# A change to a kernel

A Trainium2 kernel in raw Bass for eight cores. Each change is traced through the code before it is run; then its result is given, and at the end why.

## The inputs

From the reference program:

~~~python
D_MODEL = 1024
BATCH = 4
SEQ = 8192
DEPTH = 1
MLA_HEADS = 8
MLA_Q_LORA = 256
MLA_KV_LORA = 128
MLA_NOPE = 64
MLA_ROPE = 32
MLA_V = 64
SWA_HEADS = 8
SWA_KV_HEADS = 2
SWA_HEAD_DIM = 64
WINDOW = 128
BLOCK = 128
REL_BUCKETS = 32
REL_MAX_DIST = 128
ROPE_THETA = 10000.0
EPS = 1e-6
MLA_WIDTH = MLA_HEADS * MLA_V
SWA_WIDTH = SWA_HEADS * SWA_HEAD_DIM
MIX_WIDTH = MLA_WIDTH + SWA_WIDTH
IN_SPLITS = (MLA_Q_LORA, MLA_KV_LORA, MLA_ROPE,
             SWA_HEADS * SWA_HEAD_DIM, SWA_KV_HEADS * SWA_HEAD_DIM, SWA_KV_HEADS * SWA_HEAD_DIM,
             MIX_WIDTH)
IN_WIDTH = sum(IN_SPLITS)
def setup_inputs(seed: int = 0) -> dict:
    key = jax.random.key(seed)
    ks = jax.random.split(key, 16)
    f32 = jnp.float32
    x = jax.random.normal(ks[0], (BATCH, SEQ, D_MODEL), f32)
    offset = jax.random.randint(ks[1], (BATCH, 1), 0, 1024, dtype=jnp.int32)
    positions = (offset + jnp.arange(SEQ, dtype=jnp.int32)[None, :]).astype(jnp.int32)
    norm_gain = 1.0 + 0.05 * jax.random.normal(ks[2], (DEPTH, D_MODEL), f32)
    w_in = jax.random.normal(ks[3], (DEPTH, D_MODEL, IN_WIDTH), f32) * D_MODEL ** -0.5
    q_a_norm = 1.0 + 0.05 * jax.random.normal(ks[4], (DEPTH, MLA_Q_LORA), f32)
    w_q_b = jax.random.normal(ks[5], (DEPTH, MLA_Q_LORA, MLA_HEADS * (MLA_NOPE + MLA_ROPE)), f32) * MLA_Q_LORA ** -0.5
    kv_a_norm = 1.0 + 0.05 * jax.random.normal(ks[6], (DEPTH, MLA_KV_LORA), f32)
    w_kv_b = jax.random.normal(ks[7], (DEPTH, MLA_KV_LORA, MLA_HEADS * (MLA_NOPE + MLA_V)), f32) * MLA_KV_LORA ** -0.5
    sinks = jax.random.normal(ks[8], (DEPTH, SWA_HEADS), f32)
    rel_bias = 0.5 * jax.random.normal(ks[9], (REL_BUCKETS, SWA_HEADS), f32)
    w_out = jax.random.normal(ks[10], (DEPTH, MIX_WIDTH, D_MODEL), f32) * MIX_WIDTH ** -0.5
    final_norm = 1.0 + 0.05 * jax.random.normal(ks[11], (D_MODEL,), f32)
    return {"x": x, "positions": positions, "norm_gain": norm_gain, "w_in": w_in,
            "q_a_norm": q_a_norm, "w_q_b": w_q_b, "kv_a_norm": kv_a_norm, "w_kv_b": w_kv_b,
            "sinks": sinks, "rel_bias": rel_bias, "w_out": w_out, "final_norm": final_norm}
~~~

## The kernel

This version passes the check below. Parts that the changes do not touch are left out, as marked.

~~~python
import math
from contextlib import ExitStack
import numpy as np
import concourse.bass as bass
import concourse.mybir as mybir
from concourse.bass_utils import run_bass_kernel_spmd
F32 = mybir.dt.float32
BF16 = mybir.dt.bfloat16
I32 = mybir.dt.int32
AF = mybir.ActivationFunctionType
ALU = mybir.AluOpType
D_MODEL = 1024
# ... lines 13 to 17 left out
SBUF_END = 229376
# ... lines 19 to 25 left out
    def wait_ge(self, sem, v):
        if v > self.passed.get(sem.name, 0):
            self.passed[sem.name] = v
            self.e.wait_ge(sem, v)
def t5_thresholds():
    n = np.arange(0, 512)
    nf = np.maximum(n, 1).astype(np.float32)
    large = 16 + (np.log(nf / np.float32(16)) / np.float32(math.log(128 / 16)) * np.float32(16)).astype(np.int32)
    large = np.minimum(large, 31)
    b = np.where(n < 16, n, large)
    return [int(np.min(n[b >= k])) for k in range(1, 32)]
def step_plan(NSL):
    NT = 2 * NSL
    out = []
    seq = [0]
    def put(t, *entry):
        seq[0] += 1
        out.append((t, seq[0], entry))
    put(-60, "sq", 0, 0), put(-60, "sq", 0, 1), put(-60, "sq", 0, 2), put(-60, "sq", 0, 3)
    put(-40, "ss", 0), put(-39, "rs", 0)
    for kc in range(8):
# ... lines 47 to 49 left out
    base0 = 0.0
    for j in range(NSL + 1):
        a, o = 2 * j, 2 * j + 1
        groups = []
        if j < NSL:
            base = [("kv", a), ("kr", a), ("ks", a)]
# ... lines 56 to 58 left out
            for h in range(8):
# ... lines 60 to 62 left out
                if h in (3, 5, 7):
                    base += [("qs", j, h // 2)]
            costs = [{"kvss": 1, "qss": 2, "qh": 2}.get(b[0], 8) for b in base]
            tot, acc = sum(costs), 0
            for b, c in zip(base, costs):
                groups.append((acc / tot, b, c))
                acc += c
            if a + 2 < NT:
# ... lines 71 to 78 stand in the diff
            for n in range(8):
                f0 = 0.04 + 0.90 * n / 8
                groups.append((f0, ("sc", j - 1, n // 2, n % 2, 0), 1))
                groups.append((f0 + 0.02, ("sc", j - 1, n // 2, n % 2, 1), 1))
                groups.append((f0 + 0.13, ("pv", j - 1, n // 2, n % 2), 2))
        groups.sort(key=lambda g: g[0])
        L = sum(g[2] for g in groups)
        acc = base0
# ... lines 87 to 91 left out
        for b, t in done.items():
            if b[0] == "kvss":
                put(t + 8, "kvn", b[1])
            elif b[0] == "qss":
                put(t + 8, "qn", b[1])
            elif b[0] == "gate":
                put(t + 9, "sg", b[1], b[2])
            elif b[0] == "pv":
                put(t + 3, "yr", b[1], b[2], b[3])
                put(t + 10, "y", b[1], b[2], b[3])
            elif b[0] == "ss":
                put(t + 1, "rs", b[1])
# ... lines 104 to 111 stand in the diff
                put(base0 + (0.60 + 0.04 * k) * L, "sq", o + 2, k)
            t0 = max(base0 + 0.74 * L, done[("ss", a + 2)] + 9)
            for kc in range(8):
                put(t0 + 3 * kc, "h", a + 2, kc)
            t0 = max(t0 + 25, done[("ss", o + 2)] + 9)
            for kc in range(8):
                put(t0 + 3 * kc, "h", o + 2, kc)
        base0 = acc
# ... lines 120 to 127 left out
    for pos, en in enumerate(plan):
        if en[0] in GROUPS:
# ... lines 130 to 144 left out
def build(S):
    NSL = S // 1024
    NT = 2 * NSL
    TO = NSL * 512
    NB = max(1, NT // 4)
    SCALE = float((64 + 32) ** -0.5)
    nc = bass.Bass("TRN2", target_bir_lowering=False)
    def din(name, shape, dt=F32):
# ... lines 153 to 165 stand in the diff
    w3g_in = din("w3g", [128, 8 * 1024])
# ... lines 167 to 174 stand in the diff
    g_dram = nc.dram_tensor("g_spill", [NSL, 128, 8, 512], BF16, kind="Internal").ap()
    kr_dram = nc.dram_tensor("kr_spill", [32, S], BF16, kind="Internal").ap()
    tab_dram = nc.dram_tensor("tab_spill", [NT, 64, 512], F32, kind="Internal").ap()
    uid = [0]
    def SB(name, shape, dt, off):
        assert off % 32 == 0, (name, off)
        nb = int(np.prod(shape[1:])) * (2 if dt == BF16 else 4)
        assert SBUF_BASE <= off and off + nb <= SBUF_END, (name, off, nb)
        uid[0] += 1
        return nc.alloc_sbuf_tensor_at("%s_%d" % (name, uid[0]), list(shape), dt, offset=off)
    class Arena:
# ... lines 186 to 188 left out
        def get(self, name, shape, dt):
            nb = int(np.prod(shape[1:])) * (2 if dt == BF16 else 4)
            nb = (nb + 31) // 32 * 32
            t = SB(name, shape, dt, self.p)
            self.p += nb
            assert self.p <= self.end, (name, self.p, self.end)
            return t
    with ExitStack() as st:
        PSX = [st.enter_context(nc.psum_tensor("psx%d" % i, [128, 1024], F32)) for i in range(4)]
        def bank(i):
            return PSX[i // 2][:, (i % 2) * 512:(i % 2) * 512 + 512]
# ... lines 200 to 215 stand in the diff
        WKV = ca.get("wkv", [128, 1024], BF16)
        KVN = ca.get("kvn", [128, S], BF16)
        A0 = ca.p
        XT = [ca.get("xt%d" % i, [128, 8, 512], F32) for i in range(2)]
# ... lines 220 to 222 left out
        WA = ca.get("wa", [128, 8, 448], BF16)
        W2 = ca.get("w2", [128, 8, 256], BF16)
        WQ = ca.get("wq", [128, 2, 1024], BF16)
        B0 = ca.p
        W3Q = ca.get("w3q", [128, 8, 512], BF16)
        W3G = ca.get("w3g", [128, 8, 1024], BF16)
# ... lines 229 to 235 stand in the diff
        EB = ca.get("eb", [128, 2, 8, 128], F32)
        tmp_off = ca.p
# ... lines 238 to 240 left out
        GT = [ca.get("gt%d" % i, [128, 512], F32) for i in range(2)]
        YS = ca.get("ys", [128, 4, 128], BF16)
        RS = ca.get("rs", [128, 512], F32)
        TABO = ca.get("tabo", [128, 512], F32)
        TABX = ca.get("tabx", [128, 512], F32)
        T2 = ca.get("t2", [32, 512], F32)
        SQ2 = ca.get("sq2", [128, 2, 512], BF16)
        RS2 = ca.get("rs2", [128, 512], F32)
# ... lines 249 to 251 left out
        POSF = ta.get("posf", [128, 512], F32)
        ANG = ta.get("ang", [128, 512], F32)
        KI = ta.get("ki", [128, 512], I32)
        KF = ta.get("kf", [128, 512], F32)
        COS = ta.get("cos", [128, 512], F32)
        SIN = ta.get("sin", [128, 512], F32)
# ... lines 258 to 272 stand in the diff
        pa = Arena(A0, B0)
        KT = [pa.get("kt%d" % i, [128, S], BF16) for i in range(2)]
        VP = pa.get("vp", [128, S // 128, 3, 64], BF16)
        PT = [pa.get("pt%d" % i, [128, 2, 512], BF16) for i in range(3)]
        QR = [pa.get("qr%d" % i, [128, 2, 512], BF16) for i in range(4)]
        pb = Arena(B0, SBUF_END)
        YT = pb.get("yt", [128, 4, TO], BF16)
        WO = pb.get("wo", [128, 8, 1024], BF16)
# ... lines 281 to 285 left out
        JNK = pb.get("jnk", [128, 1024], BF16)
        RC = pb.get("rc", [128, 512], F32)
        s_cin = sem("const_loaded")
        s_const = sem("pool_const_made")
        s_wa = sem("wa_loaded")
        s_w2 = sem("w2_loaded")
        s_w3q = sem("w3q_loaded")
        s_w3g = sem("w3g_loaded")
# ... lines 294 to 300 stand in the diff
        s_tabo = sem("own_table_loaded")
        s_tabx = sem("other_table_loaded")
        s_esk = sem("exp_sinks_made")
        s_gqs = sem("query_gain_made")
# ... lines 305 to 310 stand in the diff
        s_rs = sem("rs_made")
        s_h = sem("h_piece_made")
# ... lines 313 to 317 left out
        s_vs1 = sem("vs_ones_set")
# ... lines 319 to 327 left out
        s_vp1 = sem("vp_ones_made")
        s_ql = [sem("q%d_loaded" % i) for i in range(4)]
        s_gl = [sem("g%d_loaded" % i) for i in range(2)]
        s_xo = [sem("xo%d_loaded" % i) for i in range(2)]
# ... lines 332 to 348 left out
        for en in plan:
# ... lines 350 to 357 left out
        for en in plan:
# ... lines 359 to 362 left out
        def bank_of(*en):
            return bank(where[en][0])
        def filled(*en):
            return gi[en] + 1
# ... lines 367 to 413 left out
        ff, of = {}, {}
# ... lines 415 to 426 left out
        def op_read(b, hf):
            return of[("op", b // 4, b % 4, hf)] + 1
# ... lines 429 to 446 stand in the diff
                    e.dma_start(out=tab_dram[4 * b + g, 0:32, :], in_=COS[32 * g:32 * g + 32, :]).then_inc(s_tabst[b], 16)
                    e.dma_start(out=tab_dram[4 * b + g, 32:64, :], in_=SIN[32 * g:32 * g + 32, :]).then_inc(s_tabst[b], 16)
# ... lines 449 to 462 left out
            for en in plan:
                k = en[0]
                if k == "h" and en[2] == 7 and en[1] + 2 < NT:
                    n = en[1] + 2
                    q.wait_ge(s_h, hidx[en] + 1)
                    e.dma_start(out=XT[n % 2][:].rearrange("p k t -> p (k t)"), in_=xt_in[n]).then_inc(s_x[n % 2], 16)
# ... lines 469 to 538 left out
        def pe_prog(e):
# ... lines 540 to 546 left out
            for en in plan:
# ... lines 548 to 601 left out
                elif k == "pv":
# ... lines 603 to 606 left out
                    q.wait_ge(s_vs1, 3 if j < 2 else 4)
                    for t in range(2):
# ... lines 609 to 618 stand in the diff
            def filler(en):
                if en[0] != "op":
                    b = bank(6 + ff[en] % 2) if en[1] < 3 else bank(7)
                    q.wait_ge(s_fr, ff[en] - (1 if en[1] < 3 else 0))
                if en[0] == "kn":
                    p, t = en[1], en[2]
                    q.wait_ge(s_wkv, 16)
                    e.matmul(b, lhsT=WKV[:, 128 * p:128 * p + 128], rhs=KVN[:, t * 512:(t + 1) * 512], start=True, stop=True).then_inc(s_ff, 1)
# ... lines 627 to 633 left out
                else:
# ... lines 635 to 638 left out
                    if j < NSL - 1:
                        q.wait_ge(s_rr, of[en[:4]])
                        q.wait_ge(s_fr, ff[("v", 2, NT - 1)] + 1)
# ... lines 642 to 667 left out
            for k in range(NS):
# ... lines 669 to 676 left out
                q.wait_ge(s_vp1, 2)
# ... lines 678 to 689 left out
        def act_prog(e):
            q = Eng(e)
            def sins(b):
# ... lines 693 to 712 stand in the diff
                    n = en[1]
                    q.wait_ge(s_fill, filled("ss", n))
                    if n >= 1:
                        q.wait_ge(s_h, 8 * n)
                    e.activation(out=RS[:], in_=bank_of("ss", n), func=AF.Ln, bias=EPSC[:, 0:1], scale=1.0 / D_MODEL).then_inc(free_sem("ss", n), 1)
                    q.wait_ge(free_sem("ss", n), freed("ss", n))
                    e.activation(out=RS[:], in_=RS[:], func=AF.Exp, scale=-0.5).then_inc(s_rs, 1)
                elif k == "rope":
                    sins(en[1])
                elif k in ("kv", "ql"):
                    i = en[2] if k == "ql" else 0
                    q.wait_ge(s_fill, filled(*en))
                    c = sq2cnt[en]
                    prev = [p_ for p_ in gi if p_[0] in ("kvss", "qss") and gi[p_] < gi[en]]
                    if prev:
                        q.wait_ge(s_fill, filled(*prev[-1]))
                    e.activation(out=SQ2[:, i, :], in_=bank_of(*en), func=AF.Square).then_inc(s_sq2, 1)
                elif k in ("kvss", "qss"):
                    r = rs2idx[en]
                    q.wait_ge(s_fill, filled(*en))
# ... lines 733 to 736 left out
                    e.activation(out=RS2[:], in_=bank_of(*en), func=AF.Ln, bias=EPSC[:, 0:1], scale=1.0 / (128 if k == "kvss" else 256)).then_inc(free_sem(*en), 1)
                    q.wait_ge(free_sem(*en), freed(*en))
                    e.activation(out=RS2[:], in_=RS2[:], func=AF.Exp, scale=-0.5).then_inc(s_rs2, 1)
# ... lines 740 to 745 left out
                elif k == "gate":
# ... lines 747 to 755 left out
                    T = GT[c % 2]
                    e.activation(out=T[:], in_=bank_of(*en), func=AF.Exp, scale=-1.0).then_inc(s_gact, 1)
                    q.wait_ge(s_gact, 3 * c + 1)
                    e.activation(out=T[:], in_=T[:], func=AF.Ln, bias=ONEC[:, 0:1]).then_inc(s_gact, 1)
                    q.wait_ge(s_gact, 3 * c + 2)
                    e.activation(out=T[:], in_=T[:], func=AF.Exp, scale=-1.0).then_inc(s_gact, 1)
                elif k == "sc":
                    j, i, g, t = en[1:]
                    c = 2 * (8 * j + 2 * i + g) + t
                    q.wait_ge(s_fill, filled(*en))
# ... lines 766 to 770 left out
                    e.activation(out=PX[c % 2][:], in_=bank_of(*en), func=AF.Exp).then_inc(free_sem(*en), 1)
                elif k == "yr":
# ... lines 773 to 775 left out
                    q.wait_ge(s_srow, c + 1)
                    e.activation(out=RCS[r, :], in_=RCS[r, :], func=AF.Ln).then_inc(s_srln, 1)
# ... lines 778 to 787 stand in the diff
                r = b % 2
                if b >= 2:
# ... lines 790 to 794 left out
                e.activation(out=SS4[:, r, 1:2], in_=SS4[:, r, 0:1], func=AF.Ln, bias=EPSC[:, 0:1], scale=1.0 / D_MODEL).then_inc(s_oss, 1)
                q.wait_ge(s_oss, 3 * b + 2)
                e.activation(out=SS4[:, r, 2:3], in_=SS4[:, r, 1:2], func=AF.Exp, scale=-0.5).then_inc(s_oss, 1)
            q.wait_ge(s_fill, max(filled("qh", NSL - 1, 7), filled("vs", NT - 1), filled("ql", NSL - 1, 1)))
            for k in range(NS):
# ... lines 800 to 805 left out
                e.activation(out=PT[k % 3][:, :, 0:w], in_=PSX[k % 2][:].rearrange("p (a b) -> p a b", a=2)[:, :, 0:w], func=AF.Exp).then_inc(s_exp, 1)
# ... lines 807 to 812 left out
        def dve_prog(e):
# ... lines 814 to 827 stand in the diff
                e.tensor_copy(out=KF[:], in_=KI[:]).then_inc(s_rope, 1)
                q.wait_ge(s_rope, n + 4)
                e.scalar_tensor_tensor(out=ANG[:], in0=KF[:], scalar=-C1, in1=ANG[:], op0=ALU.mult, op1=ALU.add).then_inc(s_rope, 1)
                q.wait_ge(s_rope, n + 5)
                e.scalar_tensor_tensor(out=ANG[:], in0=KF[:], scalar=-C2, in1=ANG[:], op0=ALU.mult, op1=ALU.add).then_inc(s_rope, 1)
                q.wait_ge(s_rope, n + 6)
                e.tensor_scalar(out=KF[:], in0=ANG[:], scalar1=math.pi, scalar2=-TWO_PI, op0=ALU.is_gt, op1=ALU.mult).then_inc(s_rope, 1)
                q.wait_ge(s_rope, n + 7)
                e.tensor_tensor(out=ANG[:], in0=ANG[:], in1=KF[:], op=ALU.add).then_inc(s_rope, 1)
                q.wait_ge(s_rope, n + 8)
                e.tensor_scalar(out=KF[:], in0=ANG[:], scalar1=-math.pi, scalar2=TWO_PI, op0=ALU.is_lt, op1=ALU.mult).then_inc(s_rope, 1)
                q.wait_ge(s_rope, n + 9)
                e.tensor_tensor(out=ANG[:], in0=ANG[:], in1=KF[:], op=ALU.add).then_inc(s_rope, 1)
                q.wait_ge(s_rope, n + 10)
                e.tensor_scalar(out=ANG[:], in0=ANG[:], scalar1=3.14159, scalar2=-3.14159, op0=ALU.min, op1=ALU.max).then_inc(s_rope, 1)
                q.wait_ge(s_rope, n + 11)
                e.tensor_scalar(out=KF[:], in0=ANG[:], scalar1=-1.0, scalar2=None, op0=ALU.mult).then_inc(s_rope, 1)
                q.wait_ge(s_rope, n + 12)
                e.tensor_tensor(out=KF[:], in0=KF[:], in1=ANG[:], op=ALU.max).then_inc(s_rope, 1)
            rope(0)
            e.memset(TABO[0:64, :], 1.0)
            for en in plan:
# ... lines 850 to 856 stand in the diff
                        if n >= 4:
                            q.wait_ge(s_fill, filled("gate", n // 2 - 2, 3))
                            q.wait_ge(s_fill, filled("qs", n // 2 - 2, 3))
                    else:
                        H = HX
                        if n >= 3:
                            q.wait_ge(s_fill, filled("vs", n - 2))
                            q.wait_ge(s_fill, filled("ks", n - 2))
# ... lines 865 to 870 stand in the diff
                    if n % 2 == 0:
                        T = TABO
                        q.wait_ge(s_tabo, 16 * (n // 2 + 1))
                    else:
                        T = TABX
# ... lines 876 to 879 left out
                    e.tensor_tensor(out=TABX[0:32, :], in0=b[64:96, :], in1=T[64:96, :], op=ALU.mult).then_inc(s_kr1, 1)
                    e.tensor_tensor(out=T2[:], in0=b[96:128, :], in1=T[96:128, :], op=ALU.mult).then_inc(free_sem(*en), 1)
# ... lines 882 to 885 left out
                elif k == "ks":
                    n = en[1]
                    j = n // 2
                    q.wait_ge(s_fill, filled(*en))
                    if j >= 2:
                        q.wait_ge(s_fill, filled("sc", j - 2, 3, 1, 1))
                    e.tensor_copy(out=KS[j % 2][:, (n % 2) * 512:(n % 2) * 512 + 512], in_=bank_of(*en)).then_inc(free_sem(*en), 1)
                elif k == "vs":
                    n = en[1]
                    j = n // 2
                    q.wait_ge(s_fill, filled(*en))
                    if j >= 2:
# ... lines 898 to 904 stand in the diff
                                  in_=bank_of(*en).rearrange("p (w g d) -> p w g d", w=4, g=2)).then_inc(free_sem(*en), 1)
# ... lines 906 to 912 stand in the diff
                    q.wait_ge(s_rs2, rs2idx[("qss", j)])
                    q.wait_ge(s_gqs, 1)
                    if j >= 1:
                        q.wait_ge(s_fill, filled("qh", j - 1, 7))
                    for i in range(2):
                        e.scalar_tensor_tensor(out=QN[:, i, :], in0=bank_of("ql", j, i), scalar=GQS[:, i:i + 1], in1=RS2[:],
                                               op0=ALU.mult, op1=ALU.mult).then_inc(free_sem("ql", j, i), 1)
                elif k == "qh":
                    j, h = en[1], en[2]
                    q.wait_ge(s_fill, filled(*en))
# ... lines 923 to 925 left out
                    e.tensor_tensor(out=QST[:, h, :], in0=bank_of(*en), in1=TABO[:], op=ALU.mult).then_inc(free_sem(*en), 1)
                elif k == "sg":
                    j, gt = en[1], en[2]
# ... lines 929 to 935 stand in the diff
                    e.tensor_tensor(out=SG[j % 2][:, gt, :], in0=bank_of(*ge), in1=GT[c % 2][:], op=ALU.mult).then_inc(free_sem(*ge), 1)
                elif k == "pv":
# ... lines 938 to 940 left out
                    q.wait_ge(s_fill, filled(*en))
                    q.wait_ge(s_esk, 1)
# ... lines 943 to 949 left out
                    e.tensor_tensor(out=RCS[r, :].rearrange("p (a b) -> p a b", a=4), in0=bank_of(*en)[r, :].rearrange("p (a b) -> p a b", a=4),
                                    in1=ESK[r, 4 * g:4 * g + 4].unsqueeze(2).to_broadcast([64, 4, 128]), op=ALU.add).then_inc(s_srow, 1)
                elif k == "y":
# ... lines 953 to 960 left out
                    e.tensor_tensor(out=YS[ro, :, :], in0=bank_of(*pe_)[ro, :].rearrange("p (a b) -> p a b", a=4),
                                    in1=RCS[r, :].rearrange("p (a b) -> p a b", a=4), op=ALU.mult).then_inc(free_sem(*pe_), 1)
# ... lines 963 to 1010 left out
            for k in range(NS):
# ... lines 1012 to 1023 left out
                if s == 4 * j + 3:
# ... lines 1025 to 1031 left out
                    e.tensor_tensor(out=YT[vr, p, j * 512:(j + 1) * 512], in0=acc[vr, :], in1=RC[sr, :], op=ALU.mult).then_inc(s_yn, 1)
# ... lines 1033 to 1040 left out
        def pool_prog(e):
# ... lines 1042 to 1046 left out
            e.memset(ONES[:], 1.0).then_inc(s_const, 1)
            e.memset(VS[0][:, :, 1, :], 1.0).then_inc(s_vs1, 1)
            e.memset(VS[1][:, :, 1, :], 1.0).then_inc(s_vs1, 1)
            e.dma_start(out=W2[:].rearrange("p k c -> p (k c)"), in_=w2_in).then_inc(s_w2, 16)
            e.dma_start(out=W3Q[:].rearrange("p k c -> p (k c)"), in_=w3q_in).then_inc(s_w3q, 16)
# ... lines 1052 to 1096 stand in the diff
            for b in range(NB):
                q.wait_ge(s_tabst[b], 128)
            for en in plan:
                if en[0] == "sc":
# ... lines 1101 to 1103 left out
                    if c >= 4:
                        pc = c // 2 - 2
                        q.wait_ge(s_fill, filled("pv", pc // 8, pc % 8 // 2, pc % 2))
                    e.tensor_tensor(out=PS[c % 4][:], in0=PX[c % 2][:], in1=EB[:, t, 4 * g:4 * g + 4, :].rearrange("p a b -> p (a b)"),
                                    op=ALU.mult).then_inc(s_pp, 1)
            q.wait_ge(s_qd, 16 * NSL)
# ... lines 1110 to 1116 stand in the diff
            for b in range(8):
                q.wait_ge(s_free[b], uses[b])
# ... lines 1119 to 1129 left out
def prep_inputs(inputs, B, S):
    NSL = S // 1024
    NT = S // 512
    x = np.asarray(inputs["x"], np.float32)
    pos = np.asarray(inputs["positions"], np.int32)
# ... lines 1135 to 1139 left out
    wa = kmajor(np.concatenate([w_in[:, 256:384], kr, kr[:, 16:32], kr[:, 0:16], w_in[:, 928:1056], w_in[:, 1056:1184]], axis=1))
    w2 = kmajor(w_in[:, 0:256])
# ... lines 1142 to 1145 left out
    w3q = kmajor(w_in[:, 416 + swa_order])
    w3g = kmajor(np.concatenate([w_in[:, 1184:1184 + 512], w_in[:, 1184 + 512 + swa_order]], axis=1))
    wqb = np.asarray(inputs["w_q_b"], np.float32)[0]
# ... lines 1149 to 1152 left out
    wq = kmajor(wqb[:, np.array(cols)])
    wkvb = np.asarray(inputs["w_kv_b"], np.float32)[0].reshape(128, 8, 128)
# ... lines 1155 to 1173 stand in the diff
        xb = np.zeros((S, D_MODEL), np.float32)
        pt = np.zeros((S,), np.int32)
        xo = np.zeros((NSL * 512, D_MODEL), np.float32)
        for j in range(NSL):
            for k, blk in enumerate(token_blocks(j, p)):
                r = j * 1024 + k * 128
                if blk >= 0:
                    xb[r:r + 128] = x[b, blk * 128:(blk + 1) * 128]
# ... lines 1182 to 1194 stand in the diff
    NSL = S // 1024
    out = np.zeros((B, S, D_MODEL), np.float32)
    for c in range(2 * B):
        b, p = c // 2, c % 2
        oc = np.asarray(results[c]["out"])
# ... lines 1200 to 1212 left out
~~~

## The check

Each version is built for the chip and then run in the instruction-level simulator with its race detector on. The run must end, and the outputs must be finite and agree with the reference within bounds. A version can fail by a data race, a semaphore race, a deadlock, NaN or inf, wrong values, a read of memory that it has not written, or a refusal by the build. The simulator fills memory that was never written with NaN and refuses most reads of bytes that still belong to an earlier tile.

## Change 1, to the kernel above

~~~diff
--- before.py
+++ after.py
@@ -71,8 +71,8 @@
                 groups.append((0.5, ("ss", a + 2), 8))
                 groups.append((0.86, ("ss", o + 2), 8))
         if j == 0:
-            for k in range(8):
-                groups.append((0.15 + 0.1 * k, ("eb", k), 6))
+            for k in range(4):
+                groups.append((0.80 + 0.05 * k, ("eb", k), 4))
         if j >= 1:
             for n in range(8):
                 groups.append((0.01 + 0.065 * n if n < 4 else (0.30 + (0.10 if j < NSL else 0.16) * (n - 4)), ("gate", j - 1, (n + 4) % 8), 8))
@@ -104,8 +104,9 @@
         if j == 0:
             for kc in range(8):
                 put(done[("ss", 1)] + 8 + kc, "h", 1, kc)
+            put(base0 + 50, "ind", 0), put(base0 + 55, "ind", 1)
             for b in range(1, max(1, NT // 4)):
-                put(base0 + 20 + 20 * b, "rope", b)
+                put(base0 + 10 + 30 * b, "rope", b)
         if j < NSL and a + 2 < NT:
             for k in range(4):
                 put(base0 + (0.28 + 0.04 * k) * L, "sq", a + 2, k)
@@ -153,13 +154,9 @@
         return nc.dram_tensor(name, list(shape), dt, kind="ExternalInput").ap()
     xt_in = din("xt", [NT, 128, 4096])
     x_own = din("x_own", [TO, D_MODEL])
-    pos_in = din("pos", [NT, 512], I32)
-    pos_bias = din("pos_bias", [1, 256], I32)
-    valid_in = din("valid", [128, 1])
-    consts_in = din("consts", [128, 8])
-    g1_in = din("g1", [128, 8])
-    gq_in = din("gq", [128, 2])
-    gk_in = din("gk", [128, 1])
+    pos_in = din("pos", [NB, 128, 512], I32)
+    cpack_in = din("cpack", [128, 48])
+    ipack_in = din("ipack", [128, 288], I32)
     wa_in = din("wa", [128, 8 * 448])
     w2_in = din("w2", [128, 8 * 256])
     w3q_in = din("w3q", [128, 8 * 512])
@@ -167,8 +164,6 @@
     wq_in = din("wq", [128, 2 * 1024])
     wkv_in = din("wkv", [128, 1024])
     wo_in = din("wo", [128, 8 * 1024])
-    sinks_in = din("sinks", [1, 8])
-    rbp_in = din("rbp", [33, 8])
     fg_in = din("fg", [1, D_MODEL])
     out_d = nc.dram_tensor("out", [TO, D_MODEL], F32, kind="ExternalOutput").ap()
     q_dram = nc.dram_tensor("q_spill", [NSL, 128, 8, 512], BF16, kind="Internal").ap()
@@ -200,16 +195,15 @@
         def sem(name):
             return st.enter_context(nc.semaphore(name))
         ca = Arena(SBUF_BASE, SBUF_END)
-        CONSTS = ca.get("consts", [128, 8], F32)
-        G1 = ca.get("g1", [128, 8], F32)
-        GQ = ca.get("gq", [128, 2], F32)
+        CPACK = ca.get("cpack", [128, 48], F32)
+        FREQ, SIGN, THR = CPACK[:, 0:1], CPACK[:, 1:2], CPACK[:, 2:3]
+        G1, GQ, GK, VALID = CPACK[:, 8:16], CPACK[:, 16:18], CPACK[:, 18:19], CPACK[:, 19:20]
+        SINKS, RBA, RBB = CPACK[:, 24:32], CPACK[:, 32:40], CPACK[:, 40:48]
         GQS = ca.get("gqs", [128, 2], F32)
-        GK = ca.get("gk", [128, 1], F32)
         EPSC = ca.get("eps", [128, 1], F32)
         PIH = ca.get("pih", [128, 1], F32)
         ONEC = ca.get("onec", [128, 1], F32)
         ESK = ca.get("esk", [128, 8], F32)
-        VALID = ca.get("valid", [128, 1], F32)
         SS4 = ca.get("ss4", [128, 2, 4], F32)
         ONES = ca.get("ones", [128, 128], BF16)
         TRI = ca.get("tri", [128, 128], BF16)
@@ -229,7 +223,7 @@
         HO = [ca.get("ho%d" % i, [128, 8, 512], BF16) for i in range(2)]
         sg_off = ca.p
         SG = [ca.get("sg%d" % i, [128, 8, 512], BF16) for i in range(2)]
-        IND = [SB("ind%d" % i, [96, 32, 128], BF16, sg_off + i * 8192) for i in range(2)]
+        IND = [SB("ind%d" % i, [128, 32, 128], BF16, sg_off + i * 8192) for i in range(2)]
         QS = [ca.get("qs%d" % i, [128, 4, 512], BF16) for i in range(2)]
         KS = [ca.get("ks%d" % i, [128, 1024], BF16) for i in range(2)]
         VS = [ca.get("vs%d" % i, [128, 8, 3, 64], BF16) for i in range(2)]
@@ -258,15 +252,11 @@
         POSI = SB("posi", [128, NB, 512], I32, sg_off - 8192)
         ea = Arena(ca.p, SBUF_END)
         pb_off = ea.p
-        PB = ea.get("pb", [96, 256], I32)
-        PBF = ea.get("pbf", [96, 256], F32)
-        PQT = ea.get("pqt", [96, 128], F32)
-        RBA = ea.get("rba", [96, 8], F32)
-        RBB = ea.get("rbb", [96, 8], F32)
-        RHI = ea.get("rhi", [96, 8], BF16)
-        RMI = ea.get("rmi", [96, 8], BF16)
-        RLO = ea.get("rlo", [96, 8], BF16)
-        D96 = ea.get("d96", [96, 8], BF16)
+        IPACK = ea.get("ipack", [128, 288], I32)
+        PBF = ea.get("pbf", [128, 288], F32)
+        PQT = ea.get("pqt", [128, 32], F32)
+        RBD = ea.get("rbd", [128, 8], F32)
+        DSP = ea.get("dsp", [128, 3, 8], BF16)
         TI = ea.get("ti", [128, 128], I32)
         TF = ea.get("tf", [128, 128], F32)
         TM = [SB("tm%d" % t, [128, 128], F32, pb_off + t * 512) for t in range(2)]
@@ -294,7 +284,8 @@
         s_wq = sem("wq_loaded")
         s_wkv = sem("wkv_loaded")
         s_wo = sem("wo_loaded")
-        s_posi = sem("positions_loaded")
+        s_posi = [sem("positions%d_loaded" % b) for b in range(NB)]
+        s_cpk = sem("const_pack_loaded")
         s_rope = sem("rope_angle_step")
         s_sin = sem("rope_sin_made")
         s_tabst = [sem("table%d_stored" % b) for b in range(NB)]
@@ -305,6 +296,7 @@
         s_ind = sem("bucket_indicator_made")
         s_ebm = sem("bias_factor_masked")
         s_x = [sem("xt%d_loaded" % i) for i in range(2)]
+        s_x0 = [sem("first_tile_part%d_loaded" % i) for i in range(4)]
         s_fill = sem("group_in_psum")
         s_free = [sem("bank%d_read" % b) for b in range(8)]
         s_sq = sem("x_squared")
@@ -429,18 +421,14 @@
         NOB = 4 * NSL
         def sync_prog(e):
             q = Eng(e)
-            for (t, src) in ((CONSTS, consts_in), (G1, g1_in), (GQ, gq_in), (GK, gk_in), (VALID, valid_in)):
-                e.dma_start(out=t[:], in_=src).then_inc(s_cin, 16)
-            for b in range(NB):
-                for g in range(4):
-                    e.dma_start(out=POSI[32 * g:32 * g + 32, b, :], in_=pos_in[4 * b + g:4 * b + g + 1, :].partition_broadcast(32)).then_inc(s_posi, 16)
-            e.dma_start(out=XT[0][:].rearrange("p k t -> p (k t)"), in_=xt_in[0]).then_inc(s_x[0], 16)
-            e.dma_start(out=ESK[:], in_=sinks_in.partition_broadcast(128)).then_inc(s_cin, 16)
-            e.dma_start(out=PB[:], in_=pos_bias.partition_broadcast(96)).then_inc(s_cin, 16)
-            for g in range(3):
-                e.dma_start(out=RBA[32 * g:32 * g + 32, :], in_=rbp_in[1:33, :]).then_inc(s_cin, 16)
-                e.dma_start(out=RBB[32 * g:32 * g + 32, :], in_=rbp_in[0:32, :]).then_inc(s_cin, 16)
+            e.dma_start(out=POSI[:, 0, :], in_=pos_in[0]).then_inc(s_posi[0], 16)
+            e.dma_start(out=CPACK[:], in_=cpack_in).then_inc(s_cpk, 16)
+            for i in range(4):
+                e.dma_start(out=XT[0][:, 2 * i:2 * i + 2, :].rearrange("p k t -> p (k t)"), in_=xt_in[0][:, 1024 * i:1024 * i + 1024]).then_inc(s_x0[i], 16)
+            e.dma_start(out=IPACK[:], in_=ipack_in).then_inc(s_cin, 16)
             e.dma_start(out=XT[1][:].rearrange("p k t -> p (k t)"), in_=xt_in[1]).then_inc(s_x[1], 16)
+            for b in range(1, NB):
+                e.dma_start(out=POSI[:, b, :], in_=pos_in[b]).then_inc(s_posi[b], 16)
             def store_tables(b):
                 q.wait_ge(s_sin, 2 * b + 2)
                 for g in range(4):
@@ -609,10 +597,15 @@
                         q.wait_ge(s_pp, c + t + 1)
                         m = e.matmul(bank_of(*en), lhsT=VS[j % 2][:, (1 - t) * 4 + i, g:g + 2, :], rhs=PS[(c + t) % 4][:], start=(t == 0), stop=(t == 1))
                 else:
-                    b = en[1]
-                    q.wait_ge(s_ind, b + 1)
-                    for i in range(32):
-                        m = e.matmul(bank_of(*en)[:, i * 8:(i + 1) * 8], lhsT=IND[b % 2][:, i, :], rhs=D96[:], start=True, stop=True)
+                    t = en[1] // 2
+                    q.wait_ge(s_ind, t + 1)
+                    q.wait_ge(s_const, 9)
+                    for r in range(2):
+                        lo = 32 * (2 * (en[1] % 2) + r)
+                        for i in range(32):
+                            for part in range(3):
+                                m = e.matmul(bank_of(*en)[:, (32 * r + i) * 8:(32 * r + i) * 8 + 8], lhsT=IND[t][lo:lo + 32, i, :], rhs=DSP[lo:lo + 32, part, :],
+                                             start=(part == 0), stop=(part == 2))
                 m.then_inc(s_fill, 1)
             for b in range(8):
                 q.wait_ge(s_free[b], uses[b])
@@ -693,20 +686,22 @@
                 q.wait_ge(s_rope, 13 * b + 12)
                 if b >= 1:
                     q.wait_ge(s_tabst[b - 1], 128)
-                e.activation(out=SIN[:], in_=ANG[:], func=AF.Sin, scale=CONSTS[:, 1:2]).then_inc(s_sin, 1)
+                e.activation(out=SIN[:], in_=ANG[:], func=AF.Sin, scale=SIGN).then_inc(s_sin, 1)
                 q.wait_ge(s_rope, 13 * b + 13)
                 e.activation(out=COS[:], in_=KF[:], func=AF.Sin, scale=-1.0, bias=PIH[:, 0:1]).then_inc(s_sin, 1)
-            q.wait_ge(s_cin, 16 * 13)
+            q.wait_ge(s_cpk, 16)
             q.wait_ge(s_const, 1)
             sins(0)
-            e.activation(out=ESK[:], in_=ESK[:], func=AF.Exp).then_inc(s_esk, 1)
-            e.activation(out=GQS[:], in_=GQ[:], func=AF.Copy, scale=SCALE).then_inc(s_gqs, 1)
+            e.activation(out=ESK[:], in_=SINKS, func=AF.Exp).then_inc(s_esk, 1)
+            e.activation(out=GQS[:], in_=GQ, func=AF.Copy, scale=SCALE).then_inc(s_gqs, 1)
             for en in plan:
                 k = en[0]
                 if k == "sq":
                     n, i = en[1], en[2]
-                    q.wait_ge(s_x[n % 2], 16 * (n // 2 + 1))
-                    if n >= 1:
+                    if n == 0:
+                        q.wait_ge(s_x0[i], 16)
+                    else:
+                        q.wait_ge(s_x[n % 2], 16 * ((n + 1) // 2))
                         q.wait_ge(s_fill, filled("ss", n - 1))
                     e.activation(out=SQ[:, 2 * i:2 * i + 2, :], in_=XT[n % 2][:, 2 * i:2 * i + 2, :], func=AF.Square).then_inc(s_sq, 1)
                 elif k == "rs":
@@ -778,10 +773,9 @@
                     q.wait_ge(s_srln, c + 1)
                     e.activation(out=RCS[r, :], in_=RCS[r, :], func=AF.Exp, scale=-1.0).then_inc(s_srec, 1)
                 elif k == "eb":
-                    b = en[1]
-                    t, q0 = b // 4, (b % 4) * 32
+                    t, q0 = en[1] // 2, (en[1] % 2) * 64
                     q.wait_ge(s_fill, filled(*en))
-                    e.activation(out=EB[:, t, :, q0:q0 + 32].rearrange("p h q -> p q h"), in_=bank_of(*en)[:, 0:256].rearrange("p (q h) -> p q h", h=8),
+                    e.activation(out=EB[:, t, :, q0:q0 + 64].rearrange("p h q -> p q h"), in_=bank_of(*en).rearrange("p (q h) -> p q h", h=8),
                                  func=AF.Exp).then_inc(free_sem(*en), 1)
             def out_norm(b):
                 q.wait_ge(s_rr, op_read(b, 1))
@@ -814,14 +808,13 @@
             q = Eng(e)
             def rope(b):
                 n = 13 * b
-                if b == 0:
-                    q.wait_ge(s_posi, 64 * NB)
-                    q.wait_ge(s_cin, 16 * 13)
-                else:
+                q.wait_ge(s_posi[b], 16)
+                q.wait_ge(s_cpk, 16)
+                if b >= 1:
                     q.wait_ge(s_sin, 2 * b)
                 e.tensor_copy(out=POSF[:], in_=POSI[:, b, :]).then_inc(s_rope, 1)
                 q.wait_ge(s_rope, n + 1)
-                e.tensor_scalar(out=ANG[:], in0=POSF[:], scalar1=CONSTS[:, 0:1], scalar2=None, op0=ALU.mult).then_inc(s_rope, 1)
+                e.tensor_scalar(out=ANG[:], in0=POSF[:], scalar1=FREQ, scalar2=None, op0=ALU.mult).then_inc(s_rope, 1)
                 q.wait_ge(s_rope, n + 2)
                 e.tensor_scalar(out=KI[:], in0=ANG[:], scalar1=1.0 / TWO_PI, scalar2=None, op0=ALU.mult).then_inc(s_rope, 1)
                 q.wait_ge(s_rope, n + 3)
@@ -850,7 +843,10 @@
                 k = en[0]
                 if k == "h":
                     n, kc = en[1], en[2]
-                    q.wait_ge(s_x[n % 2], 16 * (n // 2 + 1))
+                    if n == 0:
+                        q.wait_ge(s_x0[kc // 2], 16)
+                    else:
+                        q.wait_ge(s_x[n % 2], 16 * ((n + 1) // 2))
                     q.wait_ge(s_rs, n + 1)
                     if n % 2 == 0:
                         H = HO[n // 2 % 2]
@@ -865,6 +861,11 @@
                     e.scalar_tensor_tensor(out=H[:, kc, :], in0=XT[n % 2][:, kc, :], scalar=G1[:, kc:kc + 1], in1=RS[:], op0=ALU.mult, op1=ALU.mult).then_inc(s_h, 1)
                 elif k == "rope":
                     rope(en[1])
+                elif k == "ind":
+                    t = en[1]
+                    q.wait_ge(s_const, 4)
+                    e.tensor_tensor(out=IND[t][:], in0=PQT[:].unsqueeze(2).to_broadcast([128, 32, 128]),
+                                    in1=PBF[:, 32 + t * 128:160 + t * 128].unsqueeze(1).to_broadcast([128, 32, 128]), op=ALU.is_ge).then_inc(s_ind, 1)
                 elif k == "kr":
                     n = en[1]
                     q.wait_ge(s_fill, filled(*en))
@@ -898,7 +899,7 @@
                         q.wait_ge(s_fill, filled("pv", j - 2, 3, 1))
                     q.wait_ge(s_vs1, 2)
                     if n == 1:
-                        e.tensor_scalar(out=VS[0][:, 4, 1, :], in0=ONES[:, 0:64], scalar1=VALID[:, 0:1], scalar2=None, op0=ALU.mult).then_inc(s_vs1, 1)
+                        e.tensor_scalar(out=VS[0][:, 4, 1, :], in0=ONES[:, 0:64], scalar1=VALID, scalar2=None, op0=ALU.mult).then_inc(s_vs1, 1)
                     if n == 5:
                         e.memset(VS[0][:, 4, 1, :], 1.0).then_inc(s_vs1, 1)
                     e.tensor_copy(out=VS[j % 2][:, (n % 2) * 4:(n % 2) * 4 + 4, 0::2, :],
@@ -906,7 +907,7 @@
                 elif k == "kvn":
                     n = en[1]
                     q.wait_ge(s_rs2, rs2idx[("kvss", n)])
-                    e.scalar_tensor_tensor(out=KVN[:, n * 512:(n + 1) * 512], in0=bank_of("kv", n), scalar=GK[:, 0:1], in1=RS2[:],
+                    e.scalar_tensor_tensor(out=KVN[:, n * 512:(n + 1) * 512], in0=bank_of("kv", n), scalar=GK, in1=RS2[:],
                                            op0=ALU.mult, op1=ALU.mult).then_inc(free_sem("kv", n), 1)
                 elif k == "qn":
                     j = en[1]
@@ -929,7 +930,7 @@
                     c = 8 * j + (gt + 4) % 8
                     q.wait_ge(s_gact, 3 * c + 3)
                     if j == 0:
-                        q.wait_ge(s_fill, filled("eb", 7))
+                        q.wait_ge(s_fill, filled("eb", 3))
                     if j >= 2:
                         q.wait_ge(s_gd[j % 2], 16 * (j // 2))
                     ge = ("gate", j, gt)
@@ -1052,45 +1053,32 @@
             e.dma_start(out=WQ[:].rearrange("p k c -> p (k c)"), in_=wq_in).then_inc(s_wq, 16)
             e.dma_start(out=W3G[:].rearrange("p k c -> p (k c)"), in_=w3g_in).then_inc(s_w3g, 16)
             e.dma_start(out=WKV[:], in_=wkv_in).then_inc(s_wkv, 16)
-            q.wait_ge(s_cin, 16 * 13)
-            e.tensor_copy(out=PBF[:], in_=PB[:]).then_inc(s_const, 1)
-            e.tensor_tensor(out=RBA[:], in0=RBA[:], in1=RBB[:], op=ALU.subtract).then_inc(s_const, 1)
+            q.wait_ge(s_cpk, 16)
+            q.wait_ge(s_cin, 16)
+            e.tensor_copy(out=PBF[:], in_=IPACK[:]).then_inc(s_const, 1)
+            e.tensor_tensor(out=RBD[:], in0=RBA, in1=RBB, op=ALU.subtract).then_inc(s_const, 1)
             q.wait_ge(s_const, 3)
-            e.tensor_scalar(out=PQT[:], in0=PBF[:, 128:256], scalar1=CONSTS[0:96, 2:3], scalar2=None, op0=ALU.subtract).then_inc(s_const, 1)
-            e.tensor_copy(out=RHI[:], in_=RBA[:]).then_inc(s_const, 1)
+            e.tensor_scalar(out=PQT[:], in0=PBF[:, 0:32], scalar1=THR, scalar2=None, op0=ALU.subtract).then_inc(s_const, 1)
+            e.tensor_copy(out=DSP[:, 0, :], in_=RBD[:]).then_inc(s_const, 1)
             q.wait_ge(s_const, 5)
-            e.tensor_tensor(out=RBA[:], in0=RBA[:], in1=RHI[:], op=ALU.subtract).then_inc(s_const, 1)
+            e.tensor_tensor(out=RBD[:], in0=RBD[:], in1=DSP[:, 0, :], op=ALU.subtract).then_inc(s_const, 1)
             q.wait_ge(s_const, 6)
-            e.tensor_copy(out=RMI[:], in_=RBA[:]).then_inc(s_const, 1)
+            e.tensor_copy(out=DSP[:, 1, :], in_=RBD[:]).then_inc(s_const, 1)
             q.wait_ge(s_const, 7)
-            e.tensor_tensor(out=RBA[:], in0=RBA[:], in1=RMI[:], op=ALU.subtract).then_inc(s_const, 1)
+            e.tensor_tensor(out=RBD[:], in0=RBD[:], in1=DSP[:, 1, :], op=ALU.subtract).then_inc(s_const, 1)
             q.wait_ge(s_const, 8)
-            e.tensor_copy(out=RLO[:], in_=RBA[:]).then_inc(s_const, 1)
-            q.wait_ge(s_const, 9)
-            e.tensor_copy(out=D96[0:32, :], in_=RHI[0:32, :]).then_inc(s_const, 1)
+            e.tensor_copy(out=DSP[:, 2, :], in_=RBD[:]).then_inc(s_const, 1)
+            e.iota(TI[:], pattern=[[1, 128]], base=0, channel_multiplier=-1).then_inc(s_const, 1)
             q.wait_ge(s_const, 10)
-            e.tensor_copy(out=D96[32:64, :], in_=RMI[32:64, :]).then_inc(s_const, 1)
+            e.tensor_copy(out=TF[:], in_=TI[:]).then_inc(s_const, 1)
             q.wait_ge(s_const, 11)
-            e.tensor_copy(out=D96[64:96, :], in_=RLO[64:96, :]).then_inc(s_const, 1)
-            q.wait_ge(s_const, 12)
-            for b in range(8):
-                t, q0 = b // 4, (b % 4) * 32
-                if b >= 2:
-                    q.wait_ge(s_fill, filled("eb", b - 2))
-                for i in range(32):
-                    m = e.tensor_scalar(out=IND[b % 2][:, i, :], in0=PBF[:, t * 128:(t + 1) * 128], scalar1=PQT[:, q0 + i:q0 + i + 1], scalar2=None,
-                                        op0=ALU.is_le)
-                m.then_inc(s_ind, 1)
-            e.iota(TI[:], pattern=[[1, 128]], base=0, channel_multiplier=-1).then_inc(s_const, 1)
-            q.wait_ge(s_const, 13)
-            e.tensor_copy(out=TF[:], in_=TI[:]).then_inc(s_const, 1)
-            q.wait_ge(s_const, 14)
             e.tensor_scalar(out=TRI[:], in0=TF[:], scalar1=0.0, scalar2=None, op0=ALU.is_ge).then_inc(s_const, 1)
             e.tensor_scalar(out=TM[0][:], in0=TF[:], scalar1=0.0, scalar2=None, op0=ALU.is_lt).then_inc(s_const, 1)
             e.tensor_scalar(out=TM[1][:], in0=TF[:], scalar1=0.0, scalar2=None, op0=ALU.is_ge).then_inc(s_const, 1)
-            q.wait_ge(s_const, 17)
+            q.wait_ge(s_const, 14)
+            q.wait_ge(s_ind, 2)
             for t in range(2):
-                for b in range(4 * t, 4 * t + 4):
+                for b in range(2 * t, 2 * t + 2):
                     q.wait_ge(free_sem("eb", b), freed("eb", b))
                 e.tensor_tensor(out=EB[:, t, :, :], in0=EB[:, t, :, :], in1=TM[t][:].unsqueeze(1).to_broadcast([128, 8, 128]), op=ALU.mult).then_inc(s_ebm, 1)
             q.wait_ge(s_ebm, 2)
@@ -1110,7 +1098,7 @@
             q.wait_ge(s_fill, max(filled("vs", NT - 1), filled("ks", NT - 1), filled("ss", NT - 1)))
             e.memset(VP[:, :, 1, :], 1.0).then_inc(s_vp1, 1)
             q.wait_ge(s_vp1, 1)
-            e.tensor_scalar(out=VP[:, 4, 1, :], in0=ONES[:, 0:64], scalar1=VALID[:, 0:1], scalar2=None, op0=ALU.mult).then_inc(s_vp1, 1)
+            e.tensor_scalar(out=VP[:, 4, 1, :], in0=ONES[:, 0:64], scalar1=VALID, scalar2=None, op0=ALU.mult).then_inc(s_vp1, 1)
             q.wait_ge(s_fill, NG)
             for i in range(2):
                 q.wait_ge(s_gd[i], 16 * (NSL // 2))
@@ -1155,19 +1143,20 @@
     wkv = np.ascontiguousarray(np.concatenate([wkvb[:, :, 0:64].reshape(128, 512), wkvb[:, :, 64:128].reshape(128, 512)], axis=1))
     wo = np.asarray(inputs["w_out"], np.float32)[0]
     wo = kmajor(np.concatenate([wo[0:512], wo[512 + swa_order]], axis=0))
-    g1 = np.ascontiguousarray(np.asarray(inputs["norm_gain"], np.float32)[0].reshape(8, 128).T)
-    gq = np.ascontiguousarray(np.asarray(inputs["q_a_norm"], np.float32)[0].reshape(2, 128).T)
-    gk = np.ascontiguousarray(np.asarray(inputs["kv_a_norm"], np.float32)[0].reshape(128, 1))
-    sinks = np.ascontiguousarray(np.asarray(inputs["sinks"], np.float32)[0].reshape(1, 8))
     rb = np.asarray(inputs["rel_bias"], np.float32)
-    rbp = np.ascontiguousarray(np.concatenate([np.zeros((1, 8), np.float32), rb], axis=0))
+    rbp = np.concatenate([np.zeros((1, 8), np.float32), rb], axis=0)
     fg = np.ascontiguousarray(np.asarray(inputs["final_norm"], np.float32).reshape(1, D_MODEL))
-    consts = np.zeros((128, 8), np.float32)
+    consts = np.zeros((128, 48), np.float32)
     pidx = np.arange(128)
     consts[:, 0] = (10000.0 ** (-((pidx % 16).astype(np.float64)) / 16.0)).astype(np.float32)
     consts[:, 1] = np.where((pidx % 32) < 16, -1.0, 1.0)
-    thr = np.array([-2.0e9] + t5_thresholds(), np.float32)
-    consts[0:96, 2] = np.tile(thr, 3)
+    consts[:, 2] = np.tile(np.array([-2.0e9] + t5_thresholds(), np.float32), 4)
+    consts[:, 8:16] = np.asarray(inputs["norm_gain"], np.float32)[0].reshape(8, 128).T
+    consts[:, 16:18] = np.asarray(inputs["q_a_norm"], np.float32)[0].reshape(2, 128).T
+    consts[:, 18] = np.asarray(inputs["kv_a_norm"], np.float32)[0]
+    consts[:, 24:32] = np.asarray(inputs["sinks"], np.float32)[0][None, :]
+    consts[:, 32:40] = np.tile(rbp[1:33], (4, 1))
+    consts[:, 40:48] = np.tile(rbp[0:32], (4, 1))
     in_maps = []
     for c in range(2 * B):
         b, p = c // 2, c % 2
@@ -1182,13 +1171,16 @@
                     pt[r:r + 128] = pos[b, blk * 128:(blk + 1) * 128]
             xo[j * 512:(j + 1) * 512] = xb[j * 1024:j * 1024 + 512]
         xt = np.ascontiguousarray(xb.reshape(NT, 512, 8, 128).transpose(0, 3, 2, 1).reshape(NT, 128, 4096))
-        valid = np.ones((128, 1), np.float32) * (1.0 if p == 1 else 0.0)
+        cpack = consts.copy()
+        cpack[:, 19] = 1.0 if p == 1 else 0.0
         w0 = (2 + p - 1) * 128
+        ipack = np.zeros((128, 288), np.int32)
+        ipack[:, 0:32] = np.repeat(pos[b, w0 + 128:w0 + 256].reshape(4, 32), 32, axis=0)
+        ipack[:, 32:288] = pos[b, w0:w0 + 256][None, :]
+        pos_rows = np.repeat(pt.reshape(NT // 4, 4, 512), 32, axis=1)
         in_maps.append({
-            "xt": xt, "x_own": xo, "pos": np.ascontiguousarray(pt.reshape(NT, 512)),
-            "pos_bias": np.ascontiguousarray(pos[b:b + 1, w0:w0 + 256]), "valid": valid, "consts": consts,
-            "g1": g1, "gq": gq, "gk": gk, "wa": wa, "w2": w2, "w3q": w3q, "w3g": w3g, "wq": wq, "wkv": wkv, "wo": wo,
-            "sinks": sinks, "rbp": rbp, "fg": fg,
+            "xt": xt, "x_own": xo, "pos": np.ascontiguousarray(pos_rows), "cpack": cpack, "ipack": ipack,
+            "wa": wa, "w2": w2, "w3q": w3q, "w3g": w3g, "wq": wq, "wkv": wkv, "wo": wo, "fg": fg,
         })
     return in_maps
 def assemble(results, B, S):
~~~

### Trace

1. The hunks, in diff order:
   - Plan: eight "eb" groups become four. Two "ind" entries are put at 50 and 55, and "rope" b moves to 10 + 30b.
   - Inputs: `pos_in` becomes [NB,128,512]. `cpack_in` and `ipack_in` replace eight small tensors.
   - SBUF: `CPACK` with views. `IND` grows to 128 partitions. `IPACK`, `PBF`, `PQT`, `RBD`, `DSP` replace the bias scratch.
   - Semaphores: `s_posi[b]`, `s_cpk` and `s_x0[4]` are new.
   - SP: new load order, with XT[0] in four pieces.
   - PE: "eb" uses 32-row operands and three accumulated parts.
   - ACT: `SIGN`, `SINKS`, `GQ`, the x waits, and 64 queries per "eb".
   - DVE: rope waits, x waits, "ind", `VALID`, `GK`, and `filled("eb", 3)`.
   - Pool: the bias split, with IND construction removed and `s_const` renumbered.
   - Host: the matching packing.

2. Plan order. Could "ind" or the fewer "eb" groups make a cycle? For j=0, "ind" stands at 50 and 55. The "eb" fractions are 0.80, 0.85, 0.90 and 0.95 of a slab whose visible costs are well over 100. DVE "ind" waits only `q.wait_ge(s_const, 4)`. Pool reaches 4 after `s_cpk`, `s_cin` and its own arithmetic, without waiting for DVE. PE "eb" then waits `s_ind` 1 or 2 and `s_const` 9. Pool's `s_ind` 2 follows the increments PE needs. No cycle shows.

3. Loads and views. CPACK columns 0:3, 8:16, 16:18, 18, 19, 24:32, 32:40 and 40:48 are packed at those same columns by the host. DVE waits `s_cpk` in `rope(0)` before G1, GK or VALID. ACT waits it before SIGN, SINKS and GQ, and Pool before RBA, RBB, THR and VALID. IPACK is waited through `s_cin` 16, its only printed increment now. SINKS is already repeated on 128 rows. Each view has a written source.

4. First tile. Piece i loads k = 2i and 2i+1, from columns 1024i to 1024i+1023. `sq` part i reads exactly those, and `h` kc waits piece kc // 2. Later counts:
   - n=1: `s_x[1]` 16.
   - n=2: `s_x[0]` 16, because tile 0 no longer increments it.
   - n=3: 32 on `s_x[1]`.
   - n=15: 128, the eighth load of XT[1].
   - n=14: 112, the seventh load on `s_x[0]`.

   The numbers agree with the refills.

5. Positions. `np.repeat(..., 32, axis=1)` turns four rows into 128, so row 32g..32g+31 holds tile 4b+g, as the removed broadcasts did. Each b has its own semaphore. With NB=4, POSI occupies 4·512·4 = 8192 bytes, ending at sg_off over HO[1]. Could h for tile 2 overwrite row 3 before it is read? Rope 3 stands at 100. The visible groups make L roughly 160, putting h 2 near 120, later on the same DVE queue. Within the rope, the second instruction waits `s_rope` n+1 for completion of the POSI copy. That closes it; the exact L depends on left-out lines.

6. Pool counts. ONES gives 1, PBF and RBD give 3, PQT and DSP 0 give 5. The later steps give 6, 7, 8, then DSP 2 gives 9, iota 10, TF 11, and TRI with the two TM give 14. Could 4 be reached by DSP 0 before PQT, or 9 by iota before DSP 2? The Trainium skill describes GPSIMD as strict FIFO per Q7, with completion requiring all eight cores. The later instruction therefore cannot complete while the earlier one is unfinished on some core. PQT is at 4 and DSP is whole at 9. A Pool consumer of its predecessor waits each time: 3, 5, 6, 7, 8, 10, 11 and 14. A left-out wait above 14 cannot be judged.

7. Space and overlays. CPACK needs 192 bytes where the five old tensors took 160, so `ca` shifts by 32. The scratch is now 1152 + 1152 + 128 + 32 + 64 + 512 + 512 = 3552 bytes, against 1024 + 1024 + 512 + 64 + 128 + 1024 = 3776. TM covers the first 1024 bytes of IPACK. IPACK's sole reader, the PBF copy, is complete at `s_const` 3, long before TM is written at 11. The limit of the `pb` arena cannot be formed from the printed lines.

8. DVE indicators. PQT is [128,32] spread along keys, PBF is [128,128] spread along queries, and the output is [128,32,128]. Both inputs start at partition 0, so the different-quadrant hang does not arise. `pq - thr >= pk` equals the removed `pk <= pq - thr`. Each IND is 8192 bytes on its SG slot. The first `sg` waits `filled("eb", 3)`, after every PE read of both.

9. PE indexing. eb 0 uses t=0 and rows 0:32 then 32:64, and eb 1 uses 64:96 and 96:128. eb 2 and 3 repeat this for t=1. Column start is (32r+i)·8, so the last is 504..511 within one 512-column bank. Group g holds queries 32g+i, matching q0 = 64·(en[1] % 2). IND and DSP slices share a start partition. Three parts run consecutively per column set, with start on the first only. Clearing the bank's bits for the next column set hurts nothing, since the former set is finished.

10. Row tiles. Rows 0:32 and 32:64 target different row groups but the same bank. At the r boundary, the matmul on columns 248..255 is followed without a wait by one on 256..263. The Trainium skill warns that different row tiles may not write one bank at once, and reports an error at four or more columns. This is a real chip hazard, not closed by matmul program order. The detector's treatment of two writes from one engine to disjoint columns is not shown. Starts 0, 32, 64 and 96 are all positions the Trainium skill names as valid, so 96 is not a refusal by that rule.

11. ACT and the mask. Each eb reads all 512 columns as 64 × 8 after `filled(*en)` and writes queries q0..q0+63. Pool multiplies EB[t] only after both free counts, 2t and 2t+1. The loop covers eb 0 to 3 exactly, and no query is missed.

12. Weighing. Data, semaphore values and shapes agree throughout. The one open fault is the row-tile change within a bank in step 10, possible as a PSUM conflict. Its columns are disjoint and it stays on one engine's queue, so the simulator is more likely than not to let it through. The riskiest new access otherwise is DVE's read of PQT, closed by `q.wait_ge(s_const, 4)`. The forecast is a pass, with the bank conflict as the main alternative.

Verdict before the run: it passes the check (chance of passing: 60 in 100).

### Result

The version failed with a data race.

~~~text
PsumBankConflict: PSUM bank conflict (core 0): PE WRITE(psx1) and the earlier PE WRITE(psx1) both use PSUM bank 2, partitions 0-31, and nothing orders them: the earlier instruction is PE instruction #276 and engine PE is only synchronized with PE instructions through #132. PSUM collision: two Tensor Engine matmuls from different row tiles (stationary operands at SBUF partitions 0 and 32, tiling mode 32x128) write the same PSUM bank quadrant (partitions 0-127 and 0-127) without ordering. The PE array runs different row tiles of one tiling mode concurrently; on trn2 this is NRT error 1004 (PSUM_COLLISION) at 4 or more fp32 columns per matmul and silently wrong sums at 1-2 columns.
Prior Instruction I-458 :  PE Matmult out=[dt.float32@psx1_set+248:[[1024, 128], [1, 8]]] in=[dt.bfloat16@dsp_65_107_set+16:[[24, 32], [1, 8]], dt.bfloat16@ind0_26_68_set+3968:[[4096, 32], [1, 128]]] start_tensor_calc=False stop_tensor_calc=True tile_size=(32, 128) tile_position=(0, 0) 
Current Instruction I-459 :  PE Matmult out=[dt.float32@psx1_set+256:[[1024, 128], [1, 8]]] in=[dt.bfloat16@dsp_65_107_set+768:[[24, 32], [1, 8]], dt.bfloat16@ind0_26_68_set+131072:[[4096, 32], [1, 128]]] start_tensor_calc=True stop_tensor_calc=False tile_size=(32, 128) tile_position=(32, 0) 
~~~

## Trying a fix

Step 10 of the trace found this: the PE write of psx1 columns 248 to 255, I-458 at row tile 0, and the write of columns 256 to 263, I-459 at row tile 32, share bank 2 with no wait between them. One repair is to hold `r == 1` until the `r == 0` matmuls have completed.

~~~diff
--- before.py
+++ after.py
@@ -295,4 +295,5 @@
         s_gqs = sem("query_gain_made")
         s_ind = sem("bucket_indicator_made")
+        s_ebr = sem("bias_row_tile_done")
         s_ebm = sem("bias_factor_masked")
         s_x = [sem("xt%d_loaded" % i) for i in range(2)]
@@ -603,4 +604,7 @@
                     for r in range(2):
                         lo = 32 * (2 * (en[1] % 2) + r)
+                        if r == 1:
+                            m.then_inc(s_ebr, 1)
+                            q.wait_ge(s_ebr, en[1] + 1)
                         for i in range(32):
                             for part in range(3):
~~~

The last matmul of `r == 0` raises `s_ebr`, and PE waits for `en[1] + 1` before it writes from the second row tile, so counts 1 to 4 match the four groups in order. Matmuls complete in program order, so one increment covers all 96. A reused bank is already behind its free count. The risks are one more semaphore and a fault that this one hid, such as a left-out wait on `s_const` or `s_cin`. Chance of passing: 85 in 100.

The patched version passed the check.

The run confirms that a PE wait on `s_ebr` at the r boundary orders the two row tiles, and no second fault appeared; the patched version was not run on a chip. The patch cures the fault and keeps four groups of 64 queries. "A reused bank is already behind its free count" is likely, but rests on left-out lines. No other printed place needs mending.

## Why change 1 failed

The PSUM page of the Trainium skill gives the rule: different row tiles may run concurrently, and software must order their writes to one bank; disjoint columns do not help. Before the change, each "eb" matmul took all 96 rows of `IND` and `D96` from partition 0, so a group never changed row tile. A chip would be harmed: the same page reports error 1004 at four or more fp32 columns per matmul.

The trace in hindsight. Step 10 found the exact boundary and the rule, then left it as "The detector's treatment of two writes from one engine to disjoint columns is not shown". Step 12 assumed that "the simulator is more likely than not to let it through". Nothing supported that: the check names a race detector, the rule asks software to order row tiles, and its measured error starts at four columns against eight here. The printed loop crosses the r boundary once in every "eb" group, so a failure by a data race should have been forecast.

Step 9's "Clearing the bank's bits for the next column set hurts nothing" rests on the former set being finished, which holds within one row tile but was not ensured from r=0 to r=1 until the patched version added its wait. Step 12's "possible" understated an unordered pair that the loop always issues.

To carry over. When a change slices matmul operands at different 32-partition starts, list the row tile of every matmul that writes one PSUM bank quadrant and look for a wait or an explicit drain wherever the tile changes within one tiling mode; disjoint columns and one engine's queue order do not excuse it.
